# A change to a kernel

A Trainium2 kernel in Tile. Each change is traced through the code before it is run; then its result is given, and at the end why.

## The inputs

From the reference program:

~~~python
D_MODEL = 1024
BATCH = 1
SEQ = 1024
DEPTH = 1
ATT_HEADS = 8
ATT_KV_HEADS = 2
ATT_HEAD_DIM = 64
ATT_GROUP = ATT_HEADS // ATT_KV_HEADS
WINDOW = 128
ATT_BLOCK = 128
RET_HEADS = 4
RET_KEY_DIM = 128
RET_VAL_DIM = 256
RET_CHUNK = 128
D_FF = -(-8 * D_MODEL // (3 * 256)) * 256
EPS = 1e-6
ATT_Q_W = ATT_HEADS * ATT_HEAD_DIM
ATT_KV_W = ATT_KV_HEADS * ATT_HEAD_DIM
RET_QK_W = RET_HEADS * RET_KEY_DIM
RET_V_W = RET_HEADS * RET_VAL_DIM
IN_WIDTHS = (ATT_Q_W, ATT_KV_W, ATT_KV_W, RET_QK_W, RET_QK_W, RET_V_W, RET_V_W, D_MODEL, D_MODEL)
D_IN = sum(IN_WIDTHS)
HEAD_DIM = 64
D_MIX = D_MODEL
D_ATTN = D_MIX // 2
D_SGU = D_MIX - D_ATTN
N_ATTN_HEADS = D_ATTN // HEAD_DIM
N_SGU_GROUPS = D_SGU // HEAD_DIM
SGU_GROUP_DIM = D_SGU // N_SGU_GROUPS
D_IN_PROJ = 3 * D_ATTN + 2 * D_SGU
DILATED_BRANCHES = ((128, 1), (512, 4), (2048, 16))
SGU_CHUNK = 128
D_FF_2 = 4 * D_MODEL
N_REL_BUCKETS = 32
REL_MAX_DISTANCE = 1024
RMS_EPS = 1e-6
LN_EPS = 1e-5
NEG_INF = -1e30
def setup_inputs(seed=0):
    out = dict(first_inputs(seed))
    for name, value in second_inputs(seed + 1).items():
        if name != "x":
            out[name + "_2"] = value
    return out
def setup_inputs(seed=0):
    import zlib
    import numpy as np
    out = dict(_drawn_inputs(seed))
    spreads = {}
    factors = {'norm_mix': 2.763,
     'att_sinks': 28.688,
     'ret_gn_gain': 6.773,
     'norm_ffn': 3.451,
     'sgu_ln_b_2': 5.431}
    for name, (base, spread) in spreads.items():
        noise = np.random.default_rng([zlib.crc32(name.encode()), seed]).standard_normal(out[name].shape)
        drawn = base * np.exp(spread * noise) if base else spread * noise
        out[name] = __import__('jax').numpy.asarray(drawn.astype(out[name].dtype))
    for name, factor in factors.items():
        out[name] = (out[name] * factor).astype(out[name].dtype)
    return out
~~~

## The kernel

This version passes the check below. Parts that the changes do not touch are left out, as marked.

~~~python
from collections import deque
from contextlib import ExitStack
import numpy as np
import concourse.bass as bass
import concourse.tile as tile
from concourse import mybir
from concourse._compat import with_exitstack
F32 = mybir.dt.float32
F32R = mybir.dt.float32r
AF = mybir.ActivationFunctionType
ALU = mybir.AluOpType
PSUM = bass.MemoryType.PSUM
DRAM = bass.MemoryType.DRAM
P = 128
D = 1024
SEQ = 1024
NT = SEQ // P
# ... lines 18 to 22 left out
O_AQ, O_AK, O_AV, O_RQ, O_RK, O_RV, O_RG, O_GA, O_GR = 0, 512, 640, 768, 1280, 1792, 2816, 3840, 4864
RET_LOG_G = np.log(1.0 - np.exp2(-5.0 - np.arange(4, dtype=np.float64)))
ORD_S, ORD_M, ORD_V = (1, 2, 5, 6, 3, 7, 4), (1, 5, 6, 3, 2, 7, 4), (2, 1, 5, 6, 3, 7, 4)
# ... lines 26 to 28 left out
def _constants():
    c = {}
    ident = np.eye(P, dtype=np.float32)
    j = np.arange(P)[:, None].astype(np.float64)
    i = np.arange(P)[None, :].astype(np.float64)
    dect, dq = [], []
# ... lines 35 to 38 left out
    dk = np.exp(RET_LOG_G[None, :] * (127.0 - j)) * 128.0 ** -0.5
# ... lines 40 to 70 left out
class Act:
# ... lines 72 to 74 left out
        self.missing = set()
# ... lines 76 to 81 left out
        if (kp, half) not in self.t:
# ... lines 83 to 87 left out
    def half(self, kt, half):
        self.ensure(range(4 * half, 4 * half + 4))
        h, l = self.t[(kt // 2, half)]
        return h[:, kt % 2, :], l[:, kt % 2, :]
# ... lines 92 to 96 left out
class Rows:
    def __init__(self, k):
        self.k = k
        self.xn, self.rows, self.done, self.first, self.keep = {}, {}, set(), [], {}
    def turn(self, t):
        k, nc = self.k, self.k.nc
        while t not in self.xn:
            k.pump(None if k.act else 1)
        z, th, o = self.xn.pop(t), t // 4, (t % 4) * P
        if t % 4 == 0:
            for kt in range(0, 8, 2):
                self.rows[kt, th] = k.S("zr", [P, 2, 512])
            if th == 0:
                self.first = [(k.S("zh", [P, 2, 512], F32R), k.S("zl", [P, 2, 512], F32R)) for _ in range(2)]
        for q in range(2):
            tp = k.PT("tp")
            for s in range(4):
                nc.tensor.transpose(tp[:, s, :], z[:, (4 * q + s) * P : (4 * q + s + 1) * P], k.ident)
            src = [tp[:, 2 * e : 2 * e + 2, :] for e in range(2)]
            first = [[x[:, :, o : o + P] for x in y] for y in self.first] if q == 1 and th == 0 else []
            for e, (hi, lo) in enumerate(first):
                nc.scalar.copy(hi, src[e])
            for e in range(2):
                (nc.vector.tensor_copy if e else nc.scalar.copy)(self.rows[4 * q + 2 * e, th][:, :, o : o + P], src[e])
# ... lines 121 to 137 stand in the diff
    def ensure(self, tiles):
        super().ensure([x for t in tiles for x in (t, ("s", t))])
class Kern:
    NS = 43
    def __init__(self, ctx, tc, a):
        self.tc, self.nc, self.a = tc, tc.nc, a
        self.cp = ctx.enter_context(tc.tile_pool(name="cp", bufs=1))
        self.sp = ctx.enter_context(tc.tile_pool(name="sp", bufs=self.NS))
        self.rp = ctx.enter_context(tc.tile_pool(name="rp", bufs=2))
        self.hp = ctx.enter_context(tc.tile_pool(name="hp", bufs=6))
        self.mp = ctx.enter_context(tc.tile_pool(name="mp", bufs=24))
        self.pm = ctx.enter_context(tc.tile_pool(name="pm", bufs=4, space=PSUM))
        self.pt = ctx.enter_context(tc.tile_pool(name="pt", bufs=3, space=PSUM))
        self.pv = ctx.enter_context(tc.tile_pool(name="pv", bufs=1, space=PSUM))
        self.dp = ctx.enter_context(tc.tile_pool(name="dp", bufs=1, space=DRAM))
        self.n = 0
        self.pend, self.act = deque(), []
        self.parts, self.own_load = {}, {}
        self.chunks, self.pieces = [], []
# ... lines 157 to 159 left out
        self.ahead, self.cap = 1, 10 ** 9
# ... lines 161 to 163 left out
        self.new = 1
# ... lines 165 to 168 left out
    def S(self, name, shape=(P, 1024), dt=F32):
        return self.sp.tile(list(shape), dt, tag="s", name=self.nm(name))
    def H(self, name, shape=(P, 512), dt=F32):
        return self.hp.tile(list(shape), dt, tag="h", name=self.nm(name))
    def M(self, name, n):
        return self.mp.tile([P, 8], F32, tag="m", name=self.nm(name))[:, :n]
    def PM(self, name):
        return self.pm.tile([P, 512], F32, tag="mm", name=self.nm(name))
# ... lines 177 to 179 left out
        return self.pt.tile([P, 4, P], F32, tag="tp", name=self.nm(name))
    def PV(self, name):
        return self.pv.tile([P, 512], F32, tag="pv", name=self.nm(name))
    def pump(self, new=None):
        old = list(self.act)
        if self.oldest:
            for g in old:
                self._step(g)
            old = []
        for _ in range(self.new if new is None else new):
            if not self.pend or len(self.act) >= self.most:
                break
            g = self.pend.popleft()
            self.act.append(g)
            self._step(g)
        for g in reversed(old):
            self._step(g)
# ... lines 197 to 201 left out
    def drain(self, new=None):
        while self.pend or self.act:
            self.pump(new)
    def add_chunk(self, loads):
        self.chunks.append({"loads": loads, "left": 0})
        return len(self.chunks) - 1
    def add_piece(self, key, ck, shape, src):
        def emit(r):
            hi = self.S("wh", shape, F32R)
            lo = self.S("wl", shape, F32R)
            self.split(*src(hi, lo, r), late=True)
            return hi, lo
        self.add_emit(key, ck, emit)
# ... lines 215 to 218 left out
    def split(self, hi, lo, s, late=False):
# ... lines 220 to 227 left out
    def flush(self, n=None):
        n = len(self.late) if n is None else n
        ops, self.late = self.late[:n], self.late[n:]
        for op in ops:
            op()
    def load_raw(self, upto):
        while self.raw_next < len(self.chunks) and self.raw_next <= upto and self.raw_live < 2:
            ck = self.raw_next
# ... lines 236 to 241 left out
    def split_next(self):
        key, ck, emit = self.pieces[self.n_split]
# ... lines 244 to 257 left out
    def tick(self):
        n = len(self.late)
        for _ in range(2):
            if self.n_split < min(self.cap, len(self.pieces)) and self.n_split - self.n_used < self.ahead:
                self.split_next()
        self.flush(n)
    def get(self, key):
        while key not in self.ready:
            self.flush()
            self.split_next()
        if key in self.open:
            self.flush()
        self.n_used += 1
        return self.ready.pop(key)
# ... lines 272 to 287 stand in the diff
        for u, key in enumerate(keys):
            def src(hi, lo, r, u=u):
                return hi, lo, r[:, : nkt * ncol].rearrange("p (k c) -> p k c", k=nkt)[:, u * n : (u + 1) * n, :]
            self.add_piece(key, ck, [P, n, ncol], src)
    def s_chunks(self, specs):
        emits = []
        for name, w, ca, cb, *halves in specs:
            if halves:
                ck = self.add_chunk([
                    ((lambda r, s=s: r.rearrange("p (k s c) -> p k s c", k=8, s=2)[:, :, s, :]),
                     w[:, c0 : c0 + P].rearrange("(k p) c -> p k c", p=P)) for s, c0 in enumerate((ca, cb))])
                view = lambda r: r.rearrange("p (k s j c) -> p k j s c", k=8, s=2, j=2)
            elif cb == ca + P:
                ck = self.add_chunk([self.w_cols(w, 0, 8, ca, 256)])
                view = lambda r: r.rearrange("p (k s c) -> p k s c", k=8, s=2)
            else:
                ck = self.add_chunk([
# ... lines 305 to 308 left out
        def put(i, n):
            ck, e = emits[i]
# ... lines 311 to 349 left out
    def d_chunks(self, w, k0, m, key, order, cols=(0, 512), n=512, late=False):
# ... lines 351 to 354 left out
        ck = {(kh, ch): self.add_chunk([self.w_cols(w[ch], k0 + m * kh, m, cols[ch], n)])
              for kh, ch in ((0, 0), (0, 1), (1, 1), (1, 0))[: 3 if apart else 4]}
        at = {1: (0, 0), 3: (1, 1), 7: (0, 1), 2: (1, 0)}
# ... lines 358 to 372 left out
        def piece(p, j):
# ... lines 374 to 383 left out
            def emit(r):
# ... lines 385 to 397 left out
                lo = self.S("wl", shape, F32R)
# ... lines 399 to 405 left out
                elif not apart and p == 2:
                    sub(tmp[j], src, tmp[j])
                if p == 4:
                    (own if apart else tmp).pop(j)
                return hi, lo
            self.add_emit(f"{key}:{p}_{j}", ck[at[p]] if p in at else None, emit)
        for p in order:
            for j in range(nj):
                piece(p, j)
    def s_group(self, ps, w, ops, first):
        nc = self.nc
        hi, lo = w
        for i, (xh, xl) in enumerate(ops):
# ... lines 419 to 427 stand in the diff
            c = self.PM("c")
            self.s_group(c, w, op(2), True)
            t = self.S("p25", [P, 2, 512])
            nc.scalar.copy(t[:, 0, :], c)
            self.tick()
            saved[i] = [t, None]
            self.pump()
        def hoist5(i):
            n = pairs[i][0]
            w = self.get(f"{n}:5")
            b = self.PM("b")
            self.s_group(b, w, op(5), True)
            nc.scalar.copy(saved[i][0][:, 1, :], b)
            self.tick()
# ... lines 442 to 445 left out
        for i, (n, ev) in enumerate(pairs):
# ... lines 447 to 474 left out
            else:
# ... lines 476 to 481 left out
                self.s_group(a, self.get(f"{n}:7"), op(7), False)
                ev(1, 1, a, t25[:, 1, :])
                ev(1, 0, a, p4)
                self.tick()
                self.pump()
    def t_group(self, ps, w, X, half, kts, cs=0):
        nc = self.nc
        hi, lo = w
        n = len(kts)
        for i, kt in enumerate(kts):
            xh, xl = X.half(kt, half)
            wh, wl = hi[:, kt, cs : cs + P], lo[:, kt, cs : cs + P]
            nc.tensor.matmul(ps, wh, xh, start=(kt == 0), stop=False, skip_group_check=True)
            nc.tensor.matmul(ps, wh, xl, start=False, stop=False, skip_group_check=True)
# ... lines 496 to 508 stand in the diff
        for i, (kt, wh, wl) in enumerate(ws):
            xh, xl = X.tok(kt, t)
            nc.tensor.matmul(ps, xh, wh, start=(i == 0), stop=False)
            nc.tensor.matmul(ps, xh, wl, start=False, stop=False)
            nc.tensor.matmul(ps, xl, wh, start=False, stop=(i == n - 1))
            if n == 8 and i == 3 and self.mid_pump:
                self.pump()
                if mid is not None:
                    mid()
    def rstd(self, ssq, n, scale, eps):
        nc = self.nc
        v, w = self.M("rv", n), self.M("rw", n)
        nc.gpsimd.tensor_scalar(v, ssq, scale, eps, op0=ALU.mult, op1=ALU.add)
# ... lines 522 to 524 left out
    def norm_rows(self, xt, t, g_bc, done):
# ... lines 526 to 530 left out
        nc.vector.scalar_tensor_tensor(xn, xt, r, g_bc, op0=ALU.mult, op1=ALU.mult)
# ... lines 532 to 536 left out
    def plan(self):
        a = self.a
        w_in = a["w_in"][0]
        def m_full(w, c0, key):
            for c in range(2):
                self.m_chunk(w, 4 * c, 4, c0, 512, [f"{key}_{2 * c}", f"{key}_{2 * c + 1}"])
# ... lines 543 to 552 stand in the diff
            for j in range(2):
                v = wao[256 * j : 256 * j + 256, 512 * c : 512 * c + 512].rearrange("(k p) c -> p k c", p=64)
                loads.append((lambda r, j=j: r[64 * j : 64 * j + 64].rearrange("p (k c) -> p k c", k=4), v))
            ck = self.add_chunk(loads)
            for u in range(2):
                def src(hi, lo, r, u=u):
                    return hi, lo, r.rearrange("p (k c) -> p k c", k=4)[:, :, u * 256 : u * 256 + 256]
                self.add_piece(f"ao{2 * c + u}", ck, [P, 4, 256], src)
        self.d_chunks(a["w_ret_o"][0], 0, 4, "ro", ORD_S)
        self.d_chunks(a["w_out"][0], 0, 4, "wo", ORD_S)
        self.d_chunks((a["w_gate"][0], a["w_up"][0]), 0, 4, "gu", ORD_V, (0, 0))
        specs = []
        for i in range(4, DFF // P, 2):
            specs.append((f"G{i}", a["w_gate"][0], P * i, P * i + P))
# ... lines 567 to 583 left out
    def run(self):
        nc, a = self.nc, self.a
        self.plan()
        dp = self.dp
        self.ident = self.cp.tile([P, P], F32, name="ident")
        self.mhalf = self.cp.tile([P, 8], F32, name="mhalf")
        nc.vector.memset(self.mhalf, -0.5)
        X = Rows(self)
# ... lines 592 to 603 left out
        self.new = 0
# ... lines 605 to 612 left out
        rv_d = dp.tile([SEQ, 1024], F32, name="rv_d")
        turns = {(2, 0): (1, 2), (2, 1): (3,), (2, 3): (4,), (1, 0): (5,), (1, 1): (6,), (1, 2): (7,)}
        def rv_evac(p, s, ps):
            th, ch = self.OUT[p]
            t = 4 * th + s
            for i in turns.get((p, s), ()):
                X.turn(i)
            if p == 2:
                self.pump(1)
            if (p, s) == (5, 0):
                self.small_columns()
            if p == 4:
                self.ahead = 3
            if p in (2, 5, 6):
                nc.scalar.copy(self.part(p, s), ps)
                return
            f = self.H("vt")
            if p == 4:
                nc.scalar.copy(f, ps)
# ... lines 632 to 646 stand in the diff
        nc, a = self.nc, self.a
        self.gnr = self.cp.tile([16, P], F32, name="gnr")
        for r, n, key in ((0, 8, "ret_gn_gain"), (8, 4, "sgu_ln_g_2"), (12, 4, "sgu_ln_b_2")):
            nc.sync.dma_start(self.gnr[r : r + n, :], a[key][0].rearrange("(r c) -> r c", c=P))
        self.sink = self.cp.tile([P, 8], F32, name="sink")
        nc.sync.dma_start(self.sink, a["att_sinks"][0].partition_broadcast(P))
    def small_columns(self):
        nc, a = self.nc, self.a
        self.nsink = self.cp.tile([P, 8], F32, name="nsink")
        nc.vector.tensor_scalar(self.nsink, self.sink, -1.0, None, op0=ALU.mult)
        gcol = self.cp.tile([P, 16], F32, name="gcol")
        tp = self.PT("tp")
        nc.tensor.transpose(tp[:, 0, 0:16], self.gnr, self.ident[0:16, 0:16])
# ... lines 660 to 662 left out
    def block1(self, X):
        nc, a, dp = self.nc, self.a, self.dp
        gate_d = {k: [dp.tile([P, 1024], F32, name=f"{k}_d{i}") for i in range(8)] for k in ("RG", "GA", "GR")}
        rg_d, ga_d, gr_d = (gate_d[k] for k in ("RG", "GA", "GR"))
        def gate_ev(k, i):
            def ev(th, c, ps, add):
                src, f = ps, None
                if add is not None:
                    src = f = self.H("f")
                    nc.vector.tensor_tensor(f, ps, add, ALU.add)
                g = self.H("g") if k == "RG" or f is None else f
                nc.scalar.activation(g, src, AF.Tanh, scale=0.5)
                if k == "RG":
                    nc.vector.scalar_tensor_tensor(g, g, 1.0, src, op0=ALU.add, op1=ALU.mult)
# ... lines 677 to 693 stand in the diff
            f = self.H("f")
            nc.vector.tensor_tensor(f, ps, add, ALU.add)
            return f
        aq = [None] * 4
        def aq_ev(u):
            puts = {}
            def ev(th, c, ps, add):
                t = 2 * u + c
                if t not in puts:
                    aq[t], puts[t] = self.query_operand()
                puts[t](th, total(ps, add))
                if u == 1:
                    nc.sync.dma_start(aq_d[t, th], aq[t].pop(th).bitcast(F32))
            return ev
        kv = {}
        def ak_ev(th, c, ps, add):
            if not kv:
                kv["k"], kv["put"] = self.key_operand()
                kv["v"] = self.S("avt")
            if c == 0:
                kv["put"](th, total(ps, add))
            else:
# ... lines 716 to 725 stand in the diff
            for h in range(2):
                tp = self.PT("tp")
                for s in range(4):
                    t = 4 * h + s
                    nc.tensor.transpose(tp[:, s, :], avt[:, t * P : t * P + P], self.ident)
                nc.vector.tensor_copy(av[:, 512 * h : 512 * h + 512], tp.rearrange("p a b -> p (a b)"))
# ... lines 732 to 791 stand in the diff
        while self.a_done < 2:
            self.a_split(True)
        self.ahead = 2
        for i in range(8, 16, 2):
            for th in range(2):
                rows[i, th] = self.S("mg", [P, 2, 512])
        gates = deque()
        def gate_load():
            if finals:
                i, th = finals.popleft()
                t, sl = self.S("gm", [P, 2, 512]), slice(512 * th, 512 * th + 512)
                nc.sync.dma_start(t[:, 0, :], gr_d[i][:, sl])
                nc.sync.dma_start(t[:, 1, :], m_d[i][:, sl])
# ... lines 805 to 830 left out
        def wo_evac(p, s, ps):
            th, ch = self.OUT[p]
            t = 4 * th + s
            sl = res[t][:, 512 * ch : 512 * ch + 512]
# ... lines 835 to 840 left out
        self.ahead = 2
        self.d_run("wo", 8, 4, ORD_S, wo_evac)
        self.ffn1(X2, x1_d)
    def ffn1(self, X, x1_d):
        nc, a, dp = self.nc, self.a, self.dp
        mid_d = dp.tile([DFF // P, P, 1024], F32, name="mid_d")
        sg = {}
# ... lines 848 to 868 left out
        self.ahead, self.a_ahead = 2, 4
        self.d_run("gu", "gu", 4, ORD_V, gu_evac, feat=True, keep=X.keep)
        sg.clear()
        def gate_ev(i):
            def ev(th, c, ps, add):
                t = self.S("sg", [P, 2, 512]) if (i + c, 1 - th) not in sg else sg[i + c, 1 - th][1]
                sl = t[:, th, :]
                sg[i + c, th] = (sl, t)
                src = ps
                if add is not None:
                    nc.vector.tensor_tensor(sl, ps, add, ALU.add)
                    src = sl
                nc.scalar.activation(sl, src, AF.Silu)
            return ev
        def up_ev(i):
            def ev(th, c, ps, add):
                sl, t = sg[i + c, th]
                f = self.H("f")
                src = ps
                if add is not None:
                    nc.vector.tensor_tensor(f, ps, add, ALU.add)
                    src = f
                nc.vector.tensor_tensor(f, sl, src, ALU.mult)
                nc.sync.dma_start(mid_d[i + c][:, 512 * th : 512 * th + 512], f)
                sg[i + c, th] = None
                if sg.get((i + c, 1 - th), 0) is None:
                    del sg[i + c, 0], sg[i + c, 1]
            return ev
        pairs = []
        for i in range(4, DFF // P, 2):
            pairs += [(f"G{i}", gate_ev(i)), (f"U{i}", up_ev(i))]
# ... lines 900 to 911 stand in the diff
        for t in range(NT):
            res.append(self.S("x1"))
            nc.sync.dma_start(res[t], x1_d[t])
        Z = Rows(self)
        for ci, (k0, m) in enumerate(self.dchunks):
# ... lines 917 to 920 left out
            def evac(p, s, ps):
                th, ch = self.OUT[p]
                t = 4 * th + s
                sl = res[t][:, 512 * ch : 512 * ch + 512]
                nc.vector.tensor_tensor(sl, ps, sl, ALU.add)
                if last:
                    if p == 2 and s == 0:
                        self.pend.append(self.sgu_tables())
                    if p in (2, 4):
                        self.pend.append(self.final_chain(res[t], t, gf, gm, x2_d[t], Z.xn))
                    if p == 4 and s > 1:
                        Z.turn(s - 2)
                elif p in (7, 4):
                    self.a_load()
# ... lines 935 to 940 left out
    def d_queue(self, mid_d, chunks):
        self.mid_d, self.mid_rows, self.a_ready = mid_d, {}, {}
        self.a_todo = deque((c, k0, m, kept, p, j) for c, k0, m, o, kept in chunks for p in o for j in range((m + 1) // 2))
        self.a_rows = deque((k0 + m * kh + 2 * j, min(2, m - 2 * j), th) for c, k0, m, o, kept in chunks
                            for kh, th in ((0, 0), (0, 1), (1, 1), (1, 0)) for j in range((m + 1) // 2))
        self.a_tmp, self.a_done, self.a_used, self.a_ahead = {}, 0, 0, 4
        self.a_ok = lambda c, p: True
        self.a_given = None
    def a_load(self, n=1):
        for _ in range(n):
# ... lines 951 to 954 left out
    def a_split(self, force=False, s=0):
        if not self.a_todo:
            return
        c, k0, m, kept, p, j = self.a_todo[0]
# ... lines 959 to 963 left out
        while not self.a_ok(c, p) or any(q[x] not in self.mid_rows for x in need):
# ... lines 965 to 970 left out
        hi, lo = self.S("midh", [P, n, 512], F32R), self.S("midl", [P, n, 512], F32R)
# ... lines 972 to 989 left out
        self.split(hi, lo, y, late=True)
        if not kept and p in (7, 4):
            for y in need:
                del self.mid_rows[q[y]]
        self.a_ready[c, p, j] = hi, lo
    def part(self, p, s):
        th, ch = self.OUT[p]
# ... lines 997 to 1004 left out
        for _ in range(2):
# ... lines 1006 to 1009 left out
    def d_run(self, key, c, m, order, evac, feat=False, n=512, keep=None):
# ... lines 1011 to 1013 left out
        keep = {} if keep is None else keep
# ... lines 1015 to 1060 left out
    def query_operand(self):
        nc = self.nc
        q = {}
        def put(h, ps):
# ... lines 1065 to 1068 left out
            for s in range(2):
                pr, po = slice(64 * s, 64 * s + 64), slice(64 - 64 * s, 128 - 64 * s)
                nc.vector.tensor_tensor(t[po, s, :], ps[pr, :], t[pr, s, :].bitcast(F32), ALU.subtract)
        return q, put
    def key_operand(self):
        nc = self.nc
        k = [self.S("kst", dt=F32R) for _ in range(3)]
        def put(h, ps):
            sl = slice(512 * h, 512 * h + 512)
# ... lines 1078 to 1080 left out
            for s in range(2):
                pr, po = slice(64 * s, 64 * s + 64), slice(64 - 64 * s, 128 - 64 * s)
# ... lines 1083 to 1089 left out
        th = q0 // 512
# ... lines 1091 to 1099 left out
    def att1_quad(self, n, u, aq, ak, av, att):
        nc = self.nc
        nk = P if n == 0 else 2 * P
        nh = nk // P
# ... lines 1104 to 1109 left out
        for s in range(2):
            for j in range(2):
                h, x = 4 * s + 2 * u + j, 2 * s + j
                nc.vector.tensor_tensor_reduce(
                    out=z[:, x, :nk], in0=sc[s][:, 256 * j : 256 * j + nk], in1=self.alibi[h][:, c0:], scale=-0.125,
                    scalar=self.nsink[:, h : h + 1], op0=ALU.add, op1=ALU.min, accum_out=nm[:, x : x + 1])
                nc.scalar.activation(z[:, x, :nk], z[:, x, :nk], AF.Exp, bias=nm[:, x : x + 1], scale=-1.0,
# ... lines 1117 to 1121 left out
        nc.vector.tensor_tensor(den, den, es, ALU.add)
        nc.vector.reciprocal(den, den)
        pT = self.S("pT", [P, 8, P])
        for s in range(2):
            tp = self.PT("tp")
# ... lines 1127 to 1137 stand in the diff
            for j in range(2):
                x = 2 * s + j
                for e in range(nh):
                    kb = n - nh + 1 + e
                    nc.tensor.matmul(pv[:, 64 * x : 64 * x + 64], pT[:, x * nh + e, :],
                                     av[:, kb * P + 64 * s : kb * P + 64 * s + 64], start=(e == 0), stop=(e == nh - 1))
        at = self.H("at", [P, 2, 2, 64])
        nc.vector.tensor_tensor(
            at.rearrange("p j s d -> p s j d"), pv[:, 0:256].rearrange("p (s j d) -> p s j d", s=2, j=2),
            den.rearrange("p (s j) -> p s j", s=2)[:, :, :, None].to_broadcast([P, 2, 2, 64]), ALU.mult)
        yield
        tp = self.PM("tq").rearrange("p (a b) -> p a b", b=P)
        for j in range(2):
            nc.tensor.transpose(tp[:, j, :], at[:, j].rearrange("p s d -> p (s d)"), self.ident)
        hi, lo = att.pair(u, n // 4)
        att.missing.discard(2 * n + u)
# ... lines 1154 to 1187 stand in the diff
            if c == 0:
                st["mv"] = self.mp.tile([P, 8, 2], F32, tag="mv", name=self.nm("mv"), bufs=4)
            ps = self.PS("po")
# ... lines 1191 to 1197 stand in the diff
                if c == 0:
                    nc.vector.tensor_copy(new, kv)
                else:
                    nc.vector.scalar_tensor_tensor(new, st["S"], gc, kv, op0=ALU.mult, op1=ALU.add)
                st["S"] = new
            o = st["o"][c // 4][:, c % 4, :]
            nc.scalar.copy(o, po)
            bs = self.M("bs", 6)
# ... lines 1206 to 1219 stand in the diff
                if c % 4 == 3:
                    yield
            for half in range(2):
                for f in range(2):
                    tp = self.PT("tp")
                    for s in range(4):
                        nc.tensor.transpose(tp[:, s, :], st["o"][half][:, s, f * P : f * P + P], self.ident)
                    sl = slice(512 * half, 512 * half + 512)
                    nc.vector.scalar_tensor_tensor(
                        rows[2 * h, half][:, f, :], tp.rearrange("p a b -> p (a b)"), self.gn2[:, 2 * h + f : 2 * h + f + 1],
# ... lines 1230 to 1236 stand in the diff
        nc.sync.dma_start(rb, a["rel_bias_2"])
        oh = self.S("oh", [32, L_BIAS])
        nc.sync.dma_start(oh, a["c_onehot"])
        rw = self.S("rw", [8, L_BIAS])
        nc.sync.dma_start(rw, a["c_row"].partition_broadcast(8))
        R = self.S("R", [8, L_BIAS])
        for lo, hi in ((0, L_CLS), (L_CLS, L_BIAS)):
            ps = self.PS("bias")
            nc.tensor.matmul(ps[0:8, : hi - lo], rb, oh[:, lo:hi], start=True, stop=True)
            nc.vector.scalar_tensor_tensor(R[:, lo:hi], ps[0:8, : hi - lo], 8.0, rw[:, lo:hi], op0=ALU.mult, op1=ALU.add)
        d1 = dp.tile([8, L_BIAS], F32, name="bias_d1")
        nc.sync.dma_start(d1, R)
        d2 = dp.tile([8, P, L_BIAS], F32, name="bias_d2")
        nc.sync.dma_start(d2, bass.AP(tensor=d1.tensor, offset=d1.offset, ap=[[L_BIAS, 8], [0, P], [1, L_BIAS]]))
        self.bias_d = d2
    def bias_load(self, off, n, name, heads=range(8)):
        d2 = self.bias_d
        per = 1024 // n
        tiles = []
# ... lines 1256 to 1263 left out
    def block2(self, Z, x2_d):
        nc, a, dp = self.nc, self.a, self.dp
        wsT, bT = self.sgu
        pieces = self.pieces8
# ... lines 1268 to 1271 left out
        self.ahead, self.a_ahead = 2, 4
# ... lines 1273 to 1326 left out
        self.ahead = 3
# ... lines 1328 to 1333 left out
        vc, cb = [], []
# ... lines 1335 to 1339 left out
        self.cap = next(i for i, p in enumerate(self.pieces) if p[0].startswith("wp0"))
# ... lines 1341 to 1365 left out
        self.ahead = 3
        self.d_run("qk", "qk", 4, ORD_V, qk_evac, feat=True, keep=Z.keep)
        Z.keep.clear()
        self.ahead, self.cap = 0, 10 ** 9
        cb += self.bias_load(0, 384, "cb", range(4, 8))
        MX = MixAct(self, "mx", 8)
        MX.expect(range(NT))
        MX.expect(("s", t) for t in range(NT))
        vb = [self.S("vb", [P, 2, 512]) for _ in range(5)]
        for m in range(9):
            lo, hi = max(0, P * m - 64), min(SEQ, P * m + 64)
# ... lines 1377 to 1382 left out
        def wp_group(t, ch, wl):
# ... lines 1384 to 1389 left out
            sl = ys[t][:, 512 * ch : 512 * ch + 512]
# ... lines 1391 to 1417 left out
        self.ahead = 2
# ... lines 1419 to 1456 left out
    def ffn2(self, X, x3_d, turned):
        nc, a, dp = self.nc, self.a, self.dp
# ... lines 1459 to 1468 left out
        def ff_evac(p, s, ps):
            th, ch = self.OUT[p]
            if p == 2 and 1 <= s <= NT - turned:
                X.turn(turned + s - 1)
            if p in (2, 5, 6):
                nc.scalar.copy(self.part(p, s), ps)
            else:
                relu2(4 * ch + s, th, ps, self.part(p, s) if p != 4 else None)
        X.queue("ff", ORD_V)
        self.ahead, self.a_ahead = 2, 4
        self.d_run("ff", "ff", 4, ORD_V, ff_evac, feat=True, keep=X.keep)
# ... lines 1480 to 1491 stand in the diff
            if last:
                gpo = self.bcast("gpo2", a["g_post_ffn_2"][0])
            sq, yg, xs = {}, {}, {}
            def evac(p, s, ps):
                th, ch = self.OUT[p]
                t = 4 * th + s
                sl = ys[t][:, 512 * ch : 512 * ch + 512]
                if ci == 0 and p in (ORD_M[0], 5, 6, 4):
                    nc.scalar.copy(sl, ps)
                else:
                    nc.vector.tensor_tensor(sl, ps, sl, ALU.add)
                if p in (7, 4) and not last:
                    self.a_load()
                if last and p in (3, 7):
                    xs[t] = self.S("x3")
                    nc.sync.dma_start(xs[t], x3_d[t])
                    sq[t] = q = self.M("osq", 2)
                    nc.scalar.activation(self.H("junk"), sl, AF.Square, accum_out=q[:, 0:1])
                    nc.gpsimd.tensor_scalar(q[:, 0:1], q[:, 0:1], 1.0 / D, EPS, op0=ALU.mult, op1=ALU.add)
                    yg[t] = self.S("yg")
                    nc.gpsimd.tensor_tensor(yg[t][:, 512 * ch : 512 * ch + 512], sl, gpo[:, 512 * ch : 512 * ch + 512], ALU.mult)
                if last and p in (2, 4):
                    nc.scalar.activation(self.H("junk"), sl, AF.Square, accum_out=sq[t][:, 1:2])
                    nc.vector.tensor_tensor(yg[t][:, 512 * ch : 512 * ch + 512], sl, gpo[:, 512 * ch : 512 * ch + 512], ALU.mult)
                    self.pend.append(self.out_chain(yg.pop(t), xs.pop(t), t, sq[t]))
            self.d_run(f"e{k0}", k0, m, ORD_M, evac)
        self.drain()
    def out_chain(self, yg, xt, t, sq):
        nc = self.nc
        r = yield from self.rstd(sq[:, 1:2], 1, 1.0 / D, sq[:, 0:1])
        for ch in range(2):
            sl = slice(512 * ch, 512 * ch + 512)
# ... lines 1524 to 1529 left out
    def sgu_tables(self):
# ... lines 1531 to 1540 left out
        for q in range(2):
            tp = self.PT("tp")
# ... lines 1543 to 1546 left out
        ps = self.PT("sgu")
# ... lines 1548 to 1563 left out
        ps = self.PT("sgu")
# ... lines 1565 to 1571 left out
    def sgu_in(self, half, sgu_d, MX):
        def load(i):
            r = self.H("sgr")
            self.nc.sync.dma_start(r, sgu_d[i][:, 512 * half : 512 * half + 512])
            return r
        nxt = load(0)
        yield
        for i in range(4):
            r, nxt = nxt, (load(i + 1) if i < 3 else None)
            yield
            hi, lo = MX.pair(2 + i // 2, half)
# ... lines 1583 to 1586 left out
    def dil_quad(self, kind, where, u, qs, ks, vt, bias, cls_d, MX=None):
# ... lines 1588 to 1593 left out
        else:
            n = where
            lo, hi = max(0, P * n - 64), min(SEQ, P * n + 192)
# ... lines 1597 to 1617 left out
        pT = self.S("pT", [P, 8, P])
        for g in range(2):
            tp = self.PT("tp")
# ... lines 1621 to 1628 left out
            else:
                for e, (o, w, _) in enumerate(segs):
                    src = tp.rearrange("p (x e) q -> p x e q", e=2)[0:w, :, e, :]
                    dst = pT[:, 4 * g : 4 * g + 4, :].rearrange("p (x e) q -> p x e q", e=2)[0:w, :, e, :]
# ... lines 1633 to 1664 left out
        tp = self.PM("tq").rearrange("p (a b) -> p a b", b=P)
        for j in range(2):
            nc.tensor.transpose(tp[:, j, :], co[:, P * j : P * j + P], self.ident)
        hi, lo = (z[:, :, (n % 4) * P : (n % 4) * P + P] for z in MX.pair(u, n // 4))
# ... lines 1669 to 1695 left out
~~~

## The check

Each version is built for the chip and then run in the instruction-level simulator with its race detector on. The run must end, and the outputs must be finite and agree with the reference within bounds. A version can fail by a data race, a semaphore race, a deadlock, NaN or inf, wrong values, a read of memory that it has not written, or a refusal by the build. The simulator fills memory that was never written with NaN and refuses most reads of bytes that still belong to an earlier tile. Tile gives a tile its slot at its first write; tiles of one tag take their slots in the order in which the code first writes them, while other ready work may be reordered; a deadlock over slots is found when the kernel is built.

## Change 1, to the kernel above

~~~diff
--- before.py
+++ after.py
@@ -121,17 +121,14 @@
             for e, (hi, lo) in enumerate(first):
                 nc.vector.tensor_tensor(lo, src[e], hi.bitcast(F32), ALU.subtract)
         self.done.add(t)
-    def queue(self, c, order, kept=False):
+    def queue(self, c, order):
         k = self.k
-        k.d_queue(None, [(c, 0, 4, order[1:], kept)])
+        k.d_queue(None, [(c, 0, 4, order[1:], False)])
         k.mid_rows = self.rows
         k.a_ok = lambda c, p: self.done >= set(range(4 if p == 1 else 8))
         k.a_given = c, 2
         for j in range(2):
             k.a_ready[c, 2, j] = self.first[j]
-    def half(self, kt, th):
-        hi, lo = self.keep[{(0, 0): 1, (1, 0): 2, (0, 1): 8, (1, 1): 4}[kt // 4, th]][kt % 4 // 2]
-        return hi[:, kt % 2, :], lo[:, kt % 2, :]
     def ops(self, p):
         return [tuple(x[:, i % 2, :] for x in self.keep[p][i // 2]) for i in range(4)]
 class MixAct(Act):
@@ -272,16 +269,6 @@
     def w_cols(self, w, kt0, nkt, c0, ncol):
         v = w[kt0 * P : (kt0 + nkt) * P, c0 : c0 + ncol].rearrange("(k p) c -> p k c", p=P)
         return (lambda r: r[:, : nkt * ncol].rearrange("p (k c) -> p k c", k=nkt)), v
-    def t2_chunk(self, wa, ca, wb, cb, keys):
-        def load(s):
-            return lambda r: r.rearrange("p (k s c) -> p k s c", k=8, s=2)[:, :, s, :]
-        va = wa[:, ca : ca + P].rearrange("(k p) c -> p k c", p=P)
-        vb = wb[:, cb : cb + P].rearrange("(k p) c -> p k c", p=P)
-        ck = self.add_chunk([(load(0), va), (load(1), vb)])
-        for u, key in enumerate(keys):
-            def src(hi, lo, r, u=u):
-                return hi, lo, r.rearrange("p (k s c) -> p k s c", k=8, s=2)[:, :, u, :]
-            self.add_piece(key, ck, [P, 8, P], src)
     def m_chunk(self, w, kt0, nkt, c0, ncol, keys):
         ck = self.add_chunk([self.w_cols(w, kt0, nkt, c0, ncol)])
         n = nkt // len(keys)
@@ -419,9 +406,16 @@
             nc.tensor.matmul(ps, hi[:, i], xh, start=(first and i == 0), stop=False, skip_group_check=True)
             nc.tensor.matmul(ps, hi[:, i], xl, start=False, stop=False, skip_group_check=True)
             nc.tensor.matmul(ps, lo[:, i], xh, start=False, stop=(i == 3), skip_group_check=True)
-    def s_run(self, op, pairs, at={}):
+    def s_run(self, X, pairs, at={}):
         nc = self.nc
         saved = {}
+        used = dict.fromkeys(range(1, 8), 0)
+        def op(p):
+            used[p] += 1
+            ops = X.ops(p)
+            if used[p] == len(pairs):
+                del X.keep[p]
+            return ops
         def hoist2(i):
             n = pairs[i][0]
             w = self.get(f"{n}:2")
@@ -496,13 +490,6 @@
             nc.tensor.matmul(ps, wl, xh, start=False, stop=(kt == hi.shape[1] - 1), skip_group_check=True)
             if n == 8 and i == 3 and self.mid_pump:
                 self.pump()
-    def t_unit(self, w, X, evac, kts=range(8)):
-        for half in range(2):
-            ps = self.PM("mm")
-            self.t_group(ps, w, X, half, kts)
-            self.tick()
-            evac(half, ps)
-            self.pump()
     def m_group(self, ps, X, t, ws, mid=None):
         nc = self.nc
         n = len(ws)
@@ -543,10 +530,9 @@
         self.d_chunks(w_in, 0, 4, "rv", ORD_V, (O_RV, O_RV + 512), late=True)
         pairs = [(f"{k}{i}", w_in, o + P * i, o + P * i + P)
                  for k, o in (("RG", O_RG), ("GA", O_GA), ("GR", O_GR)) for i in range(0, 8, 2)]
+        pairs += [(f"RQ{h}", w_in, O_RQ + P * h, O_RK + P * h) for h in range(4)]
         pairs += [("AQ1", w_in, P, 256 + P, True), ("AK", w_in, O_AK, O_AK + P), ("AQ0", w_in, 0, 256, True)]
         self.s_chunks(pairs)
-        for h in range(4):
-            self.t2_chunk(w_in, O_RQ + P * h, w_in, O_RK + P * h, [f"rq{h}", f"rk{h}"])
         wao = a["w_att_o"][0]
         for c in range(2):
             loads = []
@@ -632,15 +618,10 @@
             else:
                 nc.vector.tensor_tensor(f, ps, self.part(p, s), ALU.add)
             nc.sync.dma_start(rv_d[t * P : (t + 1) * P, 512 * ch : 512 * ch + 512], f)
-        X.queue("rv", ORD_V + (8,), kept=True)
+        X.queue("rv", ORD_V)
         self.ahead, self.a_ahead = 2, 4
         self.d_run("rv", "rv", 4, ORD_V, rv_evac, keep=X.keep)
         self.new = 1
-        while len(X.keep) < 8:
-            self.a_split(True)
-            if ("rv", 8, 1) in self.a_ready:
-                X.keep[8] = [self.a_ready.pop(("rv", 8, j)) for j in range(2)]
-        self.flush()
         self.rv_d = rv_d
         self.block1(X)
     def small_tables(self):
@@ -677,17 +658,33 @@
                 nc.sync.dma_start(gate_d[k][i + c][:, 512 * th : 512 * th + 512], g)
             return ev
         aq_d = {(t, th): dp.tile([P, 2, 512], F32, name=f"aq_d{t}_{th}") for t in (2, 3) for th in range(2)}
+        rq_d, rk_d = ([dp.tile([P, 1024], F32, name=f"{k}_d{h}") for h in range(4)] for k in ("rq", "rk"))
         self.dk = self.cp.tile([P, 4], F32, name="dk")
-        def tables():
+        def decays():
             dec = self.S("dec")
             nc.sync.dma_start(dec, a["c_main"][:, P : 9 * P])
             self.dect = [dec[:, P * h : P * (1 + h)] for h in range(4)]
             self.dq = [dec[:, P * (4 + h) : P * (5 + h)] for h in range(4)]
             nc.sync.dma_start(self.dk, a["c_main"][:, 9 * P :])
+        def tables():
             alibi = [self.S(f"alibi{i}") for i in range(2)]
             for i in range(2):
                 nc.sync.dma_start(alibi[i], a["c_alibi"][:, 1024 * i : 1024 * i + 1024])
             self.alibi = [alibi[h // 4][:, (h % 4) * 256 : (h % 4) * 256 + 256] for h in range(8)]
+        def rqk_ev(h):
+            def ev(th, c, ps, add):
+                f, src = self.H("f"), ps
+                if add is not None:
+                    nc.vector.tensor_tensor(f, ps, add, ALU.add)
+                    src = f
+                if c == 0:
+                    nc.vector.tensor_tensor(
+                        f.rearrange("p (c i) -> p c i", i=P), src.rearrange("p (c i) -> p c i", i=P),
+                        self.dq[h][:, None, :].to_broadcast([P, 4, P]), ALU.mult)
+                elif add is None:
+                    nc.scalar.copy(f, ps)
+                nc.sync.dma_start((rk_d if c else rq_d)[h][:, 512 * th : 512 * th + 512], f)
+            return ev
         def total(ps, add):
             if add is None:
                 return ps
@@ -716,10 +713,15 @@
                 nc.vector.tensor_tensor(kv["v"][:, 512 * th : 512 * th + 512], ps, add, ALU.add)
         self.ahead = 4
         pairs = [(f"{k}{i}", gate_ev(k, i)) for k in ("RG", "GA", "GR") for i in range(0, 8, 2)]
+        pairs += [(f"RQ{h}", rqk_ev(h)) for h in range(4)]
         pairs += [("AQ1", aq_ev(1)), ("AK", ak_ev), ("AQ0", aq_ev(0))]
-        self.s_run(X.ops, pairs)
-        tables()
-        self.ahead = 1
+        self.s_run(X, pairs, {11: decays, 18: tables})
+        for t in (2, 3):
+            aq[t] = {}
+            for th in range(2):
+                aq[t][th] = q = self.S("qst", [P, 2, 512], F32R)
+                nc.sync.dma_start(q.bitcast(F32), aq_d[t, th])
+        self.ahead = 2
         ak, avt, av = kv.pop("k"), kv.pop("v"), self.S("av")
         kv.clear()
         def av_tr():
@@ -732,60 +734,48 @@
                 yield
         att = Act(self, "att", 4)
         att.expect(range(16))
-        self.pend.append(av_tr())
-        for u in range(2):
-            for n in range(NT):
-                self.pend.append(self.att1_quad(n, u, aq, ak, av, att))
         m_d = [dp.tile([P, 1024], F32, name=f"m_d{i}") for i in range(8)]
         self.ret_chunks, self.ret_heads, rows = 32, 4, {}
-        qk = []
-        for h in range(4):
-            qd, kT = self.S("qd"), self.S("kT")
-            def q_ev(half, ps):
-                nc.vector.tensor_tensor(
-                    qd[:, 512 * half : 512 * half + 512].rearrange("p (c i) -> p c i", i=P),
-                    ps.rearrange("p (c i) -> p c i", i=P),
-                    self.dq[h][:, None, :].to_broadcast([P, 4, P]), ALU.mult)
-            self.t_unit(self.get(f"rq{h}"), X, q_ev)
-            if h == 0:
-                for t in (2, 3):
-                    aq[t] = {}
-                    for th in range(2):
-                        aq[t][th] = q = self.S("qst", [P, 2, 512], F32R)
-                        nc.sync.dma_start(q.bitcast(F32), aq_d[t, th])
-            self.t_unit(self.get(f"rk{h}"), X, lambda half, ps: nc.scalar.copy(kT[:, 512 * half : 512 * half + 512], ps))
-            qk.append((qd, kT))
-            if h % 2:
-                self.queue_retention((h - 1, h), qk, rg_d, rows)
-                self.new = 2
+        ret = [self.retention(h, rq_d[h], rk_d[h], rg_d, rows) for h in range(4)]
+        chunks = [[ret[h][c] for h in (2 * g, 2 * g + 1)] for g in range(2) for c in range(10)]
+        quads = [self.att1_quad(4 * half + n, u, aq, ak, av, att) for half in range(2) for u in range(2) for n in range(4)]
+        lag, none = 2, iter(())
+        self.pend.extend([av_tr(), none, none])
+        for i in range(lag + 20):
+            self.pend.append(quads[i] if i < 16 else none)
+            self.pend.extend(chunks[i - lag] if i >= lag else [none, none])
+        self.new = 3
         self.d_queue(None, [(0, 0, 4, ORD_S, False), (8, 8, 4, ORD_S, False)])
         self.mid_rows = rows
         finals = deque((i, th) for p in (2, 3, 7, 4) for th, ch in (self.OUT[p],)
                        for i in range(4 * ch, 4 * ch + 4))
         left = [16]
         self.a_ok = lambda k0, p: self.ret_heads <= (2 if p == 1 else 0) if k0 == 0 else left[0] <= {1: 12, 2: 8}.get(p, 0)
-        def gload(i):
-            t = self.S("tga")
-            nc.sync.dma_start(t, ga_d[i])
+        def gload(g):
+            half, i = divmod(g, 8)
+            t = self.S("tga", [P, 512])
+            nc.sync.dma_start(t, ga_d[i][:, 512 * half : 512 * half + 512])
             return t
-        tga = gload(0)
-        while att.missing:
+        tga, ao = gload(0), {}
+        for g in range(16):
+            half, i = divmod(g, 8)
+            while any(2 * n + u in att.missing for n in range(4 * half, 4 * half + 4) for u in range(2)):
+                self.pump()
+            if g == 0:
+                for q in aq:
+                    del q[0]
+            if i // 2 not in ao:
+                ao[i // 2] = self.get(f"ao{i // 2}")
+            st, tg, tga = self.S("m1", [P, 512]), tga, gload(g + 1) if g < 15 else None
+            po = self.PM("ao")
+            self.t_group(po, ao[i // 2], att, half, range(4), cs=P * (i % 2))
+            self.tick()
+            nc.vector.scalar_tensor_tensor(st, tg, 1.0, po, op0=ALU.add, op1=ALU.mult)
+            nc.sync.dma_start(m_d[i][:, 512 * half : 512 * half + 512], st)
+            if g >= 11:
+                self.a_split()
             self.pump()
-        for i in range(8):
-            if i % 2 == 0:
-                ao = self.get(f"ao{i // 2}")
-            st, tg, tga = self.S("m1"), tga, gload(i + 1) if i < 7 else None
-            for half in range(2):
-                sl = slice(512 * half, 512 * half + 512)
-                po = self.PM("ao")
-                self.t_group(po, ao, att, half, range(4), cs=P * (i % 2))
-                self.tick()
-                nc.vector.scalar_tensor_tensor(st[:, sl], tg[:, sl], 1.0, po, op0=ALU.add, op1=ALU.mult)
-                if i >= 5:
-                    self.ahead = 2
-                    self.a_split()
-                self.pump()
-            nc.sync.dma_start(m_d[i], st)
+        ao.clear()
         self.new = 1
         while self.ret_chunks or self.ret_heads > 2:
             self.pump()
@@ -900,12 +890,11 @@
         self.ahead = 3
         n = len(pairs)
         self.d_queue(mid_d, [(k0, k0, m, ORD_M, False) for k0, m in self.dchunks])
-        self.s_run(X.ops, pairs, {
+        self.s_run(X, pairs, {
             n - 7: self.bias_build,
             n - 3: lambda: self.pend.append(self.d_first()),
             n - 2: lambda: setattr(self, "ahead", 4),
             n - 1: lambda: self.a_load(6)})
-        X.keep.clear()
         x2_d = [dp.tile([P, 1024], F32, name=f"x2_d{t}") for t in range(NT)]
         res = []
         self.ahead, self.a_ahead = 2, 4
@@ -1127,11 +1116,7 @@
             for j in range(2):
                 for e in range(nh):
                     nc.tensor.transpose(tp[:, j * nh + e, :], z[:, 2 * s + j, e * P : e * P + P], self.ident)
-            dst = pT[:, 2 * nh * s : 2 * nh * (s + 1), :]
-            if s == 0:
-                nc.scalar.copy(dst, tp[:, : 2 * nh, :])
-            else:
-                nc.vector.tensor_copy(dst, tp[:, : 2 * nh, :])
+            nc.scalar.copy(pT[:, 2 * nh * s : 2 * nh * (s + 1), :], tp[:, : 2 * nh, :])
         yield
         pv = self.PV("pv")
         for s in range(2):
@@ -1154,34 +1139,36 @@
         o = (n % 4) * P
         nc.scalar.copy(hi[:, :, o : o + P], tp[:, 0:2, :])
         nc.vector.tensor_tensor(lo[:, :, o : o + P], tp[:, 0:2, :], hi[:, :, o : o + P].bitcast(F32), ALU.subtract)
-    def queue_retention(self, heads, qk, rg_d, rows):
-        parts = [self.retention(h, *qk[h], rg_d, rows) for h in heads]
-        for gens in zip(*parts):
-            self.pend.extend(gens)
-    def retention(self, h, qd, kT, rg_d, rows):
-        nc = self.nc
-        v = []
+    def retention(self, h, rq_d, rk_d, rg_d, rows):
+        nc = self.nc
+        kqv, sg = {}, []
         gc = float(np.exp(RET_LOG_G[h] * 128.0))
         st = {"S": None, "o": [None, None], "mv": None}
         g_dec = self.dect[h]
-        def vload():
-            for b in range(2):
-                t = self.S("rvh", [P, 4, 256])
-                nc.sync.dma_start(
-                    t, self.rv_d[512 * b : 512 * b + 512, 256 * h : 256 * h + 256].rearrange("(t p) c -> p t c", p=P))
-                v.append(t.rearrange("p t c -> p (t c)"))
+        def load(b):
+            t, v = self.S("rkq", [P, 2, 512]), self.S("rvh", [P, 4, 256])
+            for i, src in enumerate((rk_d, rq_d)):
+                nc.sync.dma_start(t[:, i, :], src[:, 512 * b : 512 * b + 512])
+            nc.sync.dma_start(
+                v, self.rv_d[512 * b : 512 * b + 512, 256 * h : 256 * h + 256].rearrange("(t p) c -> p t c", p=P))
+            kqv[b] = t[:, 0, :], t[:, 1, :], v
+        def first():
+            load(0)
             yield
         def chunk(c):
-            cs = slice(c * P, c * P + P)
-            vc = v[c // 4][:, 256 * (c % 4) : 256 * (c % 4) + 256]
+            if c == 2:
+                load(1)
+            kT, qd, vc = (x[:, c % 4 * P : c % 4 * P + P] if i < 2 else x[:, c % 4, :] for i, x in enumerate(kqv[c // 4]))
+            if c % 4 == 3:
+                del kqv[c // 4]
             tp = self.PT("tp")
-            nc.tensor.matmul(tp[:, 0, :], kT[:, cs], qd[:, cs], start=True, stop=True)
+            nc.tensor.matmul(tp[:, 0, :], kT, qd, start=True, stop=True)
             if c < 7:
-                nc.tensor.transpose(tp[:, 1, :], kT[:, cs], self.ident)
+                nc.tensor.transpose(tp[:, 1, :], kT, self.ident)
             sd = self.H("sd", [P, 2, P])
             nc.vector.tensor_tensor(sd[:, 0, :], tp[:, 0, :], g_dec, ALU.mult)
             if c < 7:
-                nc.vector.tensor_scalar(sd[:, 1, :], tp[:, 1, :], self.dk[:, h : h + 1], None, op0=ALU.mult)
+                nc.scalar.activation(sd[:, 1, :], tp[:, 1, :], AF.Copy, scale=self.dk[:, h : h + 1])
             yield
             if c % 4 == 0:
                 st["o"][c // 4] = self.S("ro", [P, 4, 256])
@@ -1191,7 +1178,7 @@
             po, kv = ps[:, 0:256], ps[:, 256:512]
             nc.tensor.matmul(po, sd[:, 0, :], vc, start=True, stop=(c == 0))
             if c > 0:
-                nc.tensor.matmul(po, qd[:, cs], st["S"], start=False, stop=True)
+                nc.tensor.matmul(po, qd, st["S"], start=False, stop=True)
             if c < 7:
                 nc.tensor.matmul(kv, sd[:, 1, :], vc, start=True, stop=True)
                 new = self.hp.tile([P, 256], F32, tag="st", name=self.nm("st"), bufs=4)
@@ -1206,14 +1193,15 @@
             nc.vector.bn_stats(bs, o)
             nc.vector.bn_aggr(st["mv"][:, c, :], bs)
             self.ret_chunks -= 1
+            if c == 5:
+                for f in range(2):
+                    sg.append(self.S("sgr"))
+                    nc.sync.dma_start(sg[f], rg_d[2 * h + f])
         def finish():
             yield
             r = yield from self.rstd(st["mv"][:, :, 1], 8, 1.0, EPS)
-            sg = [self.S("sgr") for _ in range(2)]
             for half in range(2):
                 rows[2 * h, half] = self.S("rrow", [P, 2, 512])
-            for f in range(2):
-                nc.sync.dma_start(sg[f], rg_d[2 * h + f])
             for c in range(8):
                 o = st["o"][c // 4][:, c % 4, :]
                 nc.vector.tensor_scalar(o, o, st["mv"][:, c, 0:1], r[:, c : c + 1], op0=ALU.subtract, op1=ALU.mult)
@@ -1230,7 +1218,7 @@
                         sg[f][:, sl], op0=ALU.mult, op1=ALU.mult)
                     yield
             self.ret_heads -= 1
-        return [vload()] + [chunk(c) for c in range(8)] + [finish()]
+        return [first()] + [chunk(c) for c in range(8)] + [finish()]
     def bias_build(self):
         nc, a, dp = self.nc, self.a, self.dp
         rb = self.cp.tile([32, 8], F32, name="rb")
@@ -1480,12 +1468,11 @@
         pairs = [(f"F{i}", lambda th, c, ps, add, i=i: relu2(i + c, th, ps, add)) for i in range(8, DFF2 // P, 2)]
         self.ahead = 3
         self.d_queue(mid_d, [(k0, k0, m, ORD_M, False) for k0, m in self.echunks])
-        self.s_run(X.ops, pairs, {
+        self.s_run(X, pairs, {
             len(pairs) - 3: lambda: self.pend.append(self.d_first()),
             len(pairs) - 2: lambda: setattr(self, "ahead", 4),
             len(pairs) - 1: lambda: self.a_load(6)})
         self.ahead, self.a_ahead = 2, 4
-        X.keep.clear()
         ys = [self.S("y2") for _ in range(NT)]
         for ci, (k0, m) in enumerate(self.echunks):
             last = ci == len(self.echunks) - 1
~~~

### Trace

1. Hunks in order.
 - `Rows.queue` loses `kept`, and its queue entry now carries `False`. `Rows.half` goes.
 - `t2_chunk` and `t_unit` go.
 - `s_run` takes `X`, counts uses per product, and drops `X.keep[p]` at the last use.
 - `plan`: four `RQ{h}` pairs enter `s_chunks` before `AQ1`. The rq/rk chunks go.
 - `run`: the product 8 loop and its `flush` go.
 - `block1`: new DRAM `rq_d`, `rk_d`, new `rqk_ev` (tag `h`), and `decays` split from `tables` at indices 11 and 18. Attention and retention are interleaved three per pump, and the `ao` loop runs by halves.
 - `ffn1`, `ffn2`: new `s_run` signature.
 - `att1_quad`: both pT copies on ScalarE.
 - `retention`: operands are loaded per half from DRAM (tag `s`), the decay multiply is on ScalarE, and `sg` is loaded at c == 5.

2. `queue`: does `False` free rows too early? `if not kept and p in (7, 4)` deletes `mid_rows` entries, which here are `self.rows`. `a_ok` requires all eight turns done for every p other than 1, so no `turn` writes afterwards. The order (1, 5, 6, 3, 7, 4) is that of `X.queue("ff", ORD_V)`, which was already called without `kept`. The only printed reader of product 8 was `Rows.half`, now removed.

3. Removed `flush`: are low halves of `keep` still late? The loop before it existed for product 8. Product 4, split last now, is read by `d_run` itself. The flush points there are left out.

4. `s_run`: `used[p] == len(pairs)` needs one `op(p)` per pair and product. The printed calls (`hoist2`, `hoist5`, product 7) make one each; lines 447 to 474 are left out. The tuple of views is made before `del X.keep[p]`, so the last group still has its operands. Dropping a Python entry moves no instruction.

5. Key order. `plan` gives 12 gate pairs, RQ0..3, AQ1, AK, AQ0, which is 19. `block1` builds the same 19 in the same order. RQ0 has ca = 768 and cb = 1280, so it takes the two-load branch, with c = 0 as q and c = 1 as k. The rest of that branch is left out.

6. Tables. Index 11 is GR6 and RQ0 is 12, so `self.dq` exists before the first `rqk_ev`. Index 18 is AQ0, before any quad reads `self.alibi`. `self.dect` is read when `retention(...)` is built, after `s_run`.

7. `rqk_ev`, four cases.
 - add None, c = 0: f = ps·dq.
 - add None, c = 1: ScalarE copy of ps.
 - add given, c = 0: f = ps + add, then f·dq in place with equal patterns.
 - add given, c = 1: the sum is stored.
 Each (c, th) lands in its own 512 columns of head h. VectorE takes at most one tensor from PSUM; the second operand is the SBUF table. Legal.

8. Retention load. `enumerate((rk_d, rq_d))` puts k at index 0 and q at 1, and `kqv[b] = t[:, 0, :], t[:, 1, :], v` unpacks as `kT, qd, vc`. For c = 0 the slice is 0:128 of b = 0; for c = 5 it is 128:256 of b = 1; for c = 7 it is 384:512. `load(1)` runs at c = 2, before c = 4 reads it, and `del kqv[0]` at c = 3 follows the unpack. These are tracked DRAM tiles, so the loads wait for the stores.

9. ScalarE multiply: `AF.Copy` with a [128,1] scale. The Trainium skill's ScalarE activation page gives func(scale·in + bias) with a per-partition pointer scale, and the source may be PSUM. The output is SBUF fp32. The value is the same as the VectorE multiply's.

10. Generator order. `pend` holds av_tr and two empty iterators, then triples. With `self.new = 3`, each pump takes at most one whole period, so chunk c and c + 1 of a head do not start together. Chunk 0 steps one pump after `first`. Chunk c's second step, which uses `st["S"]`, follows chunk c − 1's by a pump. `finish` yields first, so chunk 7's statistics are written before `rstd`. `sg` fills at chunk 5's second step, before `finish` reads `sg[f]`. `av_tr` starts two quads' steps ahead of the first pv.

11. Quads: 4·half + n, both u, cover n = 0..7. At g = 0 the loop has waited for keys 0..7, so every reader of `aq[t][0]` is emitted, and `del q[0]` is harmless. Quads of half 1 take th = 1. `t_group` on `att` with half 0 reads pairs (0,0) and (1,0), both filled.

12. `ao` loop: g = 0 reads ga_d[0] columns 0:512; g = 8 reads ga_d[0] columns 512:1024; g = 15 ends with no further load. m_d receives both halves of all eight. `ao0..3` are fetched at g = 0, 2, 4, 6 and reused from the dict for half 1.

13. Slots of tag `s` (43), the hardest question. During the last pair there are at most 28 kept, less those already used, plus dec 1, alibi 2, kst 3, avt 1, qst 4: 39. The old code had 32 + 4 + 4 = 40 there. Weights are extra in both.

14. Second peak, near i = 15 (chunk 2 of heads 2 and 3, g about 4).
 - kst 3, av 1, qst 2, dec 1, alibi 2: 9.
 - ao 8, att 6, tga 1, next weight about 2: 17.
 - Heads 0 and 1: ro 4, sgr 4. Heads 2 and 3: kqv 8, ro 2. That is 18.
 - z and pT: about 3.
 The code-order sum is near 47, above 43.

15. Is that a cycle? A late first write blocks only later first writes of its tag. If the second `load` waits, chunk 2 and chunk 3 still have their operands in `kqv[0]`. Their `sd` come from tag `h`, written in code before the `at` of the stalled quads, because new generators step first and old ones in reverse. They free four slots without a new `s` tile. Steps of `finish` before the rrow write also proceed. The yields at lines left out move the peak. No closed cycle is shown, but the margin is thin.

16. PSUM: the pt, pm and pv users keep their form. `tp[:, 0]` and `tp[:, 1]` are one tile, now read by VectorE and ScalarE. The Trainium skill's PSUM page makes such a pair collide unless ordered; the tile is one tensor in one bank, and same-bank accesses of two engines within a tensor are serialized.

17. Weighing. Data, names and order close. The remaining risk is a slot deadlock around `load(1)` for heads 2 and 3, ranked first if anything fails; a hidden user of `Rows.half` or `kept` comes second. The riskiest new access is `kqv[c // 4]` read from `rq_d`/`rk_d`, closed by `kqv[b] = t[:, 0, :], t[:, 1, :], v` with the load issued two chunks ahead. The forecast is a pass.

Verdict before the run: it passes the check (chance of passing: 64 in 100).

### Result

The version deadlocked.

~~~text
DeadlockException: Deadlock detected!
Tile rrow_890_4716 (needed by I-4988, InstTensorScalarPtr from kernel.py::1216) is waiting for a slot of tag 's' of pool 'sp' (bufs=43); all of that tag's slots are held by atth0_0_655_3833, atth0_1_847_4546, atth1_0_753_4187, atth1_1_957_4973, attl0_0_656_3834, attl0_1_848_4547, attl1_0_754_4188, attl1_1_958_4974, av_605_3630, dec_422_2509, pT_951_4946, rkq_858_4592, rkq_860_4597, rkq_937_4902, rkq_941_4913, ro_667_3873, ro_672_3884, ro_765_4227, ro_769_4238, ro_908_4792, ro_913_4803, rrow_888_4710, rvh_859_4593, rvh_861_4598, rvh_938_4903, rvh_942_4914, sgr_792_4326, sgr_793_4328, sgr_797_43 [cut]
Tile tp_975_5043 (needed by I-5044, InstMatmult from kernel.py::1118) is waiting for a slot of tag 'tp' of pool 'pt' (bufs=3); all of that tag's slots are held by tp_960_4983, tp_964_5008, tp_966_5014.
If the tiles on a line above must be live at the same time, raise bufs= for their tag or give some of them another tag.
  line 1679, in kernel: with tile.TileContext(nc) as tc:
~~~

## Trying a fix

Head 0 or 1 of `finish` needs a slot for `rrow_890`, and all 43 of tag `s` are held. The list, cut after `sgr_793` and a partial name, shows eight `rkq`/`rvh` tiles of heads 2 and 3: `load(1)` at `c == 2` wrote 937, 938, 941 and 942 while 858 to 861 still serve chunk 3. Eight att tiles, six `ro` and the `sgr` tiles are held too. The cut part likely has the eight `ao` weights, kept for half 1, and a piece fetched early by `self.ahead = 2`. The second line, `tp_975` with three `tp` slots held, likely follows from the first. Step 14 placed this peak; step 15 overlooked that `rrow` itself can block. The change's early load and raised `ahead` set it off. A repair can remove slots at this peak; these two prefetches can wait without losing the interleaving.

~~~diff
--- before.py
+++ after.py
@@ -722,5 +722,5 @@
                 aq[t][th] = q = self.S("qst", [P, 2, 512], F32R)
                 nc.sync.dma_start(q.bitcast(F32), aq_d[t, th])
-        self.ahead = 2
+        self.ahead = 1
         ak, avt, av = kv.pop("k"), kv.pop("v"), self.S("av")
         kv.clear()
@@ -1157,5 +1157,5 @@
             yield
         def chunk(c):
-            if c == 2:
+            if c == 4:
                 load(1)
             kT, qd, vc = (x[:, c % 4 * P : c % 4 * P + P] if i < 2 else x[:, c % 4, :] for i, x in enumerate(kqv[c // 4]))
~~~

Four operand tiles and at least two weight tiles leave the peak, so both first `rrow` tiles fit; a recount in code order gives at most about 41 of 43 through chunk 4. `load(1)` still precedes the unpack of `kqv[1]`. Both edits only postpone slots. Chunk 4 now briefly overlaps the second step of chunk 3 with eight operand tiles. Later phases, hidden by this deadlock and partly left out, are the main risk. Chance of passing: 72 in 100.

The patched version passed the check.

The run confirms that delaying `load(1)` and lowering `self.ahead` together cure the deadlock, with the interleaving kept; it was not run on a chip. Neither hunk ran alone, and "at most about 41 of 43" rests on left-out yields and splits. Against "overlooked that `rrow` itself can block", step 15 limits its escape to "Steps of `finish` before the rrow write". Given up: operands loaded two chunks early and one piece of look-ahead.

## Why change 1 failed

Tag `s` is overcommitted, and tag "tp" fills behind it. A release has to be reachable without the write that waits for it. The PSUM tile that feeds the first write of `rows[2 * h, half][:, f, :]` stays held until that write runs, while the transposes of `att1_quad` need one of only three "tp" slots before z and then pT can be freed. By the spacing of the instruction numbers, one holder is likely the `finish` tile and the other two the first steps of two retention chunks. Why those two cannot complete is not shown.

Before the change, the `ao` loop began only once `att.missing` was empty, rebound `ao` at every second i, and raised `self.ahead` to 2 only at i = 5. The change starts that loop once the first half's keys have left `att.missing`, while quads of the second half and retention are still under way, and keeps each fetched weight in the dict `ao` for the second half. The `del q[0]` that the change adds to the loop only removes Python references and is likely inert. The cure is by margin.

On a chip. The build stops while the instructions are being ordered, so no program exists and nothing reaches a chip.

The trace in hindsight. Step 15 went wrong at "They free four slots without a new `s` tile." It followed one tag and did not ask whether those steps could finish while the write for `rrow` waits. Its premise "A late first write blocks only later first writes of its tag" is false as well: the write that waits for `rrow` also keeps the "tp" tile that it reads, and so withholds a slot of another tag. `chunk` opens with `tp = self.PT("tp")`, `finish` and `att1_quad` transpose into the same kind of tile, and the pool has `bufs=3`. Step 16 dismissed the pool as keeping "their form", although the interleaving of its users was new.

Step 14 counted near 47 against 43, yet left out rrow. At its own moment, i near 15, the `finish` generators of heads 0 and 1, queued at i = 11, reach that write. It took att as 6 where eight are live, and it counted kst, qst and alibi, which are absent from the printed part of a list in name order.

Steps 15 and 17 looked for the block at `load(1)`. Those loads had obtained their slots and were holding them against a later write; the patched version, which delays them and also looks one piece less ahead, passed. A sum above the limit was softened into a pass instead of being traced across both pools.

To carry over. When a change interleaves two pipelines that share an SBUF tag and a PSUM tag, and the SBUF count comes near its slots or exceeds them, check whether every step that would free a slot first needs a PSUM slot held by a step that waits for SBUF. Count look-ahead weights, operands loaded early and output tiles at that moment.
